# A change to a kernel

A Trainium2 kernel in raw Bass. Each change is traced through the code before it is run; then its result is given, and at the end why.

## The inputs

From the reference program:

~~~python
D_MODEL = 1024
BATCH = 1
SEQ = 128
DEPTH = 2
DEC_BATCH = 1
DEC_SEQ = 256
PAST_LEN = 128
F32 = jnp.float32
GRID_W = 64
N_HEADS = 8
N_KV_HEADS = 2
GQA_GROUP = N_HEADS // N_KV_HEADS
HEAD_DIM = 128
ATTN_W = N_HEADS * HEAD_DIM
KV_W = N_KV_HEADS * HEAD_DIM
WINDOW = 128
Q_BLOCK = 128
BAND = Q_BLOCK + 2 * WINDOW
ROPE_BASE = 10000.0
ROPE_PAIRS_PER_AXIS = HEAD_DIM // 4
D_RNN = 1024
LRU_BLOCKS = 16
LRU_BW = D_RNN // LRU_BLOCKS
LRU_C = 8.0
CONV_W = 4
CONV_LEFT = 2
N_EXPERTS = 16
N_GROUPS = 4
EXPERTS_PER_GROUP = N_EXPERTS // N_GROUPS
TOP_K = 2
D_EXPERT = 512
N_ADA = 6
EPS = 1e-6
IN_SPLITS = [ATTN_W, ATTN_W + KV_W, ATTN_W + 2 * KV_W, ATTN_W + 2 * KV_W + D_RNN,
             ATTN_W + 2 * KV_W + 2 * D_RNN, ATTN_W + 2 * KV_W + 2 * D_RNN + D_MODEL]
IN_COLS = ATTN_W + 2 * KV_W + 2 * D_RNN + 2 * D_MODEL
kernel_name = "hybrid_dit_prefix_swa_rglru_moe_step"
~~~

The reference program's inputs, by name, type and shape:

~~~text
x_prompt: float32 [1, 128, 1024]
x_sample: float32 [1, 256, 1024]
cache_k: float32 [1, 2, 128, 2, 128]
cache_v: float32 [1, 2, 128, 2, 128]
state_h: float32 [1, 2, 2, 1024]
c: float32 [1, 1024]
c_ctx: float32 [1024]
norm1_g: float32 [2, 1024]
norm2_g: float32 [2, 1024]
w_ada: float32 [2, 1024, 6144]
b_ada: float32 [2, 6144]
w_in: float32 [2, 1024, 5632]
conv_w: float32 [2, 4, 1024]
conv_b: float32 [2, 1024]
lru_wa: float32 [2, 2, 16, 64, 64]
lru_ba: float32 [2, 2, 1024]
lru_wx: float32 [2, 2, 16, 64, 64]
lru_bx: float32 [2, 2, 1024]
lru_lambda: float32 [2, 2, 1024]
attn_sink: float32 [2, 8]
w_attn_proj: float32 [2, 1024, 1024]
w_rnn_proj: float32 [2, 1024, 1024]
w_out: float32 [2, 1024, 1024]
router_w: float32 [1024, 16]
router_b: float32 [16]
w_gate_up: float32 [2, 16, 1024, 1024]
w_down: float32 [2, 16, 512, 1024]
final_norm_g: float32 [1024]
~~~

## The kernel

This version passes the check below. Parts that the changes do not touch are left out, as marked.

~~~python
import math
from contextlib import ExitStack
import numpy as np
import concourse.bass as bass
from concourse import mybir
F32 = mybir.dt.float32
F32R = mybir.dt.float32r
BF16 = mybir.dt.bfloat16
U32 = mybir.dt.uint32
I32 = mybir.dt.int32
ALU = mybir.AluOpType
ACT = mybir.ActivationFunctionType
AX = mybir.AxisListType
P = 128
D = 1024
KT = D // P
DEPTH = 2
CTX, LAT = 128, 256
T = CTX + LAT
TT = T // P
# ... lines 21 to 23 left out
LATK = LAT + P
NADA = 6
NE, NG, EG = 16, 4, 4
# ... lines 27 to 29 left out
SLOTS = 3
CAP = 128
# ... lines 32 to 34 left out
MORE = (2 * T - 1) // CAP
BLOCKS = NE + MORE
EVEN = BLOCKS + BLOCKS % 2
SEG = 3
CW = CTX + SEG + LAT
# ... lines 40 to 43 left out
W_IN_COL = {"q0": 0, "q1": 512, "kv": 1024, "xr0": 1536, "xr1": 2048, "gr0": 2560, "gr1": 3072,
            "ga0": 3584, "ga1": 4096, "gb0": 4608, "gb1": 5120}
ADA_FIRST = range(4)
ADA_START = (0, 2, 1, 3)
def chunk_order():
# ... lines 49 to 58 stand in the diff
                o += [(l, f"dn{e - 1}.{q}") for q in range(2)]
        o += [(l, f"dn{NE - 1}.{q}") for q in range(2)]
# ... lines 61 to 63 left out
SPOTS = 8
# ... lines 65 to 68 left out
def chunk_slots():
    last, slot_uses, spot_uses, out = [-1] * SPOTS, [0] * SLOTS, [0] * SPOTS, []
# ... lines 71 to 83 left out
SPLIT = [(kind, n) for kind in ("q", "xr", "gr", "ap", "rp", "wo") for n in range(KT)]
SPLIT_AT = {t: n for n, t in enumerate(SPLIT)}
EARLY = 3 * KT
AHEAD = 2
PAIRS_OF_PARTS = 3
# ... lines 89 to 96 stand in the diff
        o += [(l, "k", 0), (l, "k", 1), (l, "kvc", 0), (l, "vl", 0), (l, "vl", 1)]
        for h in range(HEADS):
# ... lines 99 to 101 left out
        for j in range(KT):
# ... lines 103 to 105 left out
            if j % 4 == 3:
                o.append((l, "ada", 6 + j // 4))
        for i in range(3 * KT):
            o.append((l, ("gr", "ga", "gb")[i // KT], i % KT))
            if i in (3, 7):
# ... lines 111 to 121 stand in the diff
    return o
RANK_AFTER = (2, 4)
def tran_order():
    o = [(0, "vec", 0)] + [(0, "mod", c) for c in ADA_START] + [(l, "vec", 0) for l in range(1, DEPTH)]
    o += [(l, "kc", 0) for l in range(DEPTH)]
    for l in range(DEPTH):
# ... lines 128 to 133 left out
        if l + 1 < DEPTH:
            o += [(l + 1, "mod", c) for c in ADA_FIRST[0:2]]
        for i in range(2 * TT):
            o.append((l, "h2", i))
# ... lines 138 to 146 stand in the diff
def build(nc, x_prompt, x_sample, cache_k, cache_v, state_h, c, c_ctx, norm1_g, norm2_g, w_ada, b_ada,
          w_in, conv_w, conv_b, lru_wa, lru_ba, lru_wx, lru_bx, lru_lambda, attn_sink, w_attn_proj,
# ... lines 149 to 151 left out
    with ctx:
# ... lines 153 to 160 left out
        def S(name):
            if name not in sems:
                sems[name] = ctx.enter_context(nc.semaphore(name))
            return sems[name]
# ... lines 165 to 183 left out
        before = con[:, 1024:1152]
        sumsel = con[:, 1152:1154]
# ... lines 186 to 190 left out
        num_c = con[:, 1193 + BLOCKS:1193 + BLOCKS + CAP]
# ... lines 192 to 206 left out
        pr = sb("pr", [P, 2, LATK])
        pt = sb("pt", [P, 2, LATK])
        smx = sb("smx", [P, 2, 8])
        tmp = sb("tmp", [P, 7, CW])
# ... lines 211 to 216 stand in the diff
        rw = sb("rw", [P, KT, 32])
# ... lines 218 to 221 left out
        ids_f = sb("ids_f", [P, BLOCKS])
        shift_k = sb("shift_k", [P, KVH, 2])
        rstd_c = sb("rstd_c", [P, TT])
        slot_gate = sb("slot_gate", [P, EVEN])
# ... lines 226 to 231 left out
        ids = sb("ids", [P, BLOCKS], U32)
# ... lines 233 to 235 left out
        grf = gr[:, :, :].rearrange("p k t -> p (k t)")
# ... lines 237 to 252 left out
        xgT_high, xgT_low = (gaf_r[:, i * 1024:(i + 1) * 1024] for i in range(2))
        actT_high, actT_low = (gaf_r[:, 2048 + i * 512:2560 + i * 512] for i in range(2))
        by_k = lambda flat, k: flat.rearrange("p (k c) -> p k c", k=k)
        def place(name, after, past=0, dt=F32):
# ... lines 257 to 280 left out
        hot_c = gbf_r[:, 0:6 * CAP].rearrange("p (i c) -> p i c", i=6)
        hot_b = gbf_r[:, 768:768 + 6 * EVEN].rearrange("p (i b) -> p i b", i=6)
        same_b = tmp[:, 4, 0:6 * EVEN].rearrange("p (i b) -> p i b", i=6)
# ... lines 284 to 289 stand in the diff
        G_pair, TB_pair, SB_pair = all_banks[:, 0:2, :], all_banks[:, 3:5, :], all_banks[:, 5:7, :]
        G, TB, SB, OB = banks[0:3], banks[3:5], banks[5:7], banks[7]
        sum_banks = [OB, TB[0], TB[1], G[2], SB[0], SB[1], G[0], G[1]]
# ... lines 293 to 298 left out
        def g_free(g):
            return S(f"gbank_read{G_AT[g] % 3}")
        def g_read(eng, g):
            eng.wait_ge(g_free(g), G_AT[g] // 3 + 1)
        def t_ready(eng, g):
            eng.wait_ge(S("tran_done"), T_AT[g] + 1)
            return TB[T_AT[g] % 2]
        def t_free(g):
            return S(f"tbank_read{T_AT[g] % 2}")
        def t_read(eng, g):
            eng.wait_ge(t_free(g), T_AT[g] // 2 + 1)
        def split_no(l, kind, n):
            return l * len(SPLIT) + SPLIT_AT[kind, n]
        def w_high_part(kind, n):
            at = SPLIT_AT[kind, n]
            return w_parts[at % PAIRS_OF_PARTS][0] if at < EARLY else late_high[at % LATE_HIGHS]
        def w_low_part(l, kind, n):
            at = SPLIT_AT[kind, n]
# ... lines 317 to 415 left out
        def _(pe):
# ... lines 417 to 421 left out
            def t_take(g):
                n = T_AT[g]
                if n >= 2:
                    pe.wait_ge(S(f"tbank_read{n % 2}"), n // 2)
                return TB[n % 2]
            def run_on(bank, times, width=512):
                for _ in range(times):
                    pe.matmul(bank[:, 0:width], ident, con[:, 256:256 + width], start=True, stop=True)
# ... lines 430 to 451 left out
            def modulation(l, cc):
                s = weights(l, f"ada{cc}")
                bank = g_take((l, "ada", cc))
                for k in range(KT):
                    g = 32 * (k % 4)
                    mm = pe.matmul(bank[g:g + 32, :], cpad[:, k, :], slot_kn(s)[:, k, :],
                                   start=(k < 4), stop=(k >= 4), tile_position=(0, g))
                mm.then_inc(S("gemm_done"), 1)
            def mod_sum(l, cc):
# ... lines 461 to 469 stand in the diff
                                 skip_group_check=True)
# ... lines 471 to 475 left out
            pe.transpose(OB[:, 0:16], crow[:, :], ident[0:16, 0:16]).then_inc(S("cond_tran"), 1)
            xs = grf[:, 0:3072].rearrange("p (t n) -> p t n", t=TT)
            def x_turned_in(t):
                pe.wait_ge(S(f"x_loaded{t}"), 16)
                for i in range(2):
# ... lines 481 to 483 left out
                    for k in range(4):
                        kk = i * 4 + k
# ... lines 486 to 495 left out
            def vectors_turned(l):
# ... lines 497 to 499 left out
                pe.transpose(bank[:, 128:192], vrow[0:64, l, 1, :], ident[0:64, 0:64]).then_inc(S("tran_done"), 1)
# ... lines 501 to 513 left out
            for l in range(DEPTH):
# ... lines 515 to 565 left out
                def scores(u):
# ... lines 567 to 577 left out
                    pe.matmul(SB[u % 2][:, LAT:LATK], q, kcT[:, l, g, :], start=True, stop=True,
                              skip_group_check=True).then_inc(S("scores_done"), 1)
                def probs_turned(u):
# ... lines 581 to 585 left out
                    mm.then_inc(S("tran_done"), 1)
# ... lines 587 to 600 left out
                for i in range(3 * KT):
# ... lines 602 to 614 left out
                    if i >= KT:
# ... lines 616 to 619 left out
                        for which, name in ((0, "gate_a"), (1, "gate_x")):
                            bank = g_take((l, name, n))
                            pe.matmul(bank[:, 0:CW], gatew[:, which, n % 2, :], xc[:, j, :],
# ... lines 623 to 629 stand in the diff
                    for k in range(KT):
                        g = 32 * (k % 4)
                        mm = pe.matmul(SB[0][g:g + 32, 0:2], rw[:, k, :], modT[:, 24 + k, :],
                                       start=(k < 4), stop=(k >= 4), tile_position=(0, g))
                    mm.then_inc(S("shift_logits"), 1)
                pe.wait_ge(S("att_split"), (l + 1) * HEADS)
                for name, high, low in (("ap", parts_r[:, 0], parts_r[:, 1]), ("rp", qT_r, gr_r),
                                        ("wo", parts_r[:, 0], parts_r[:, 1])):
                    for n in range(KT):
# ... lines 639 to 653 stand in the diff
                    pe.wait_ge(S("router_a"), l * KT + k + 1)
# ... lines 655 to 674 left out
                def h2_rows(i):
# ... lines 676 to 680 left out
                    pe.matmul(bank[:, :], rs[:, t * P:(t + 1) * P], shift_diag[:, min(t, 1), half * 512:(half + 1) * 512],
                              start=False, stop=True, skip_group_check=True).then_inc(S("tran_done"), 1)
                def rank():
# ... lines 684 to 690 left out
                    mm.then_inc(S("tran_done"), 1)
# ... lines 692 to 696 left out
                bank = t_take((l, "state", 0))
# ... lines 698 to 711 stand in the diff
                        for k in range(4):
                            kk = i * 4 + k
                            mm = pe.transpose(dst_banks[i][:, k * CAP:(k + 1) * CAP],
                                              xrows[0:CAP, kk * P:(kk + 1) * P], ident[0:CAP, 0:CAP])
# ... lines 716 to 730 left out
                def split_piece(name, out, high, low, q, pieces, low_ready):
# ... lines 732 to 744 left out
                                           start=False, stop=(q == pieces - 1 and k == 1))
# ... lines 746 to 758 stand in the diff
                    pe.wait_ge(S("xgT_high"), n + 1)
                    if e == 0:
                        done = G_AT[(l + 1, "ada", 3) if l + 1 < DEPTH else (l, "logits", 0)]
                        for b in range(2):
                            pe.wait_ge(S(f"gbank_read{b}"), len(range(b, done + 1, 3)))
                    for q in range(4):
                        split_piece(f"gu{e}", G, by_k(xgT_high, KT), by_k(xgT_low, KT), q, 4,
# ... lines 766 to 771 stand in the diff
                    for q in range(2):
                        split_piece(f"dn{e}", SB if e < NE - 1 else G, by_k(actT_high, 4), by_k(actT_low, 4), q, 2,
                                    (S("actT_low"), n + 1))
                def aturn(e):
                    n = l * NE + e
                    pe.wait_ge(S("act_ready"), n + 1)
# ... lines 778 to 793 stand in the diff
                pe.wait_ge(S("blocks_known"), l + 1)
# ... lines 795 to 871 left out
        def _(ac):
            chain = [0]
            def link(ins):
                chain[0] += 1
                ins.then_inc(S("act_chain"), 1)
                ac.wait_ge(S("act_chain"), chain[0])
# ... lines 878 to 892 left out
            ac.activation(cvec[:, :], OB[:, 0:16], ACT.Copy).then_inc(S("cvec_ready"), 1)
            ac.activation(tmp[:, 6, 0:16], OB[:, 0:16], ACT.Tanh, scale=0.5).then_inc(S("cond_tanh"), 1)
# ... lines 895 to 901 left out
            def ada_copy(l, cc):
                bank = g_ready(ac, (l, "ada", cc))
# ... lines 904 to 911 stand in the diff
            ada_copy(0, 0)
            rms(0)
            for cc in ADA_START[1:]:
                ada_copy(0, cc)
            ac.wait_ge(S("lam_abs"), 1)
            ac.activation(sp[:, 1, :, :], sp[:, 0, :, :], ACT.Exp, scale=-1.0).then_inc(S("lam_exp"), 1)
            for l in range(DEPTH):
                def high_part(at):
# ... lines 920 to 922 left out
                    if at >= EARLY + LATE_HIGHS:
                        ac.wait_ge(S("gemm_done"), G_AT[(l, *SPLIT[at - LATE_HIGHS])] + 1)
                    elif at > EARLY:
                        ac.wait_ge(S("gemm_done"), G_AT[(l, "gb", KT - 1)] + 1)
                    elif PAIRS_OF_PARTS <= at < EARLY:
                        ac.wait_ge(S("gemm_done"), G_AT[(l, *SPLIT[at - PAIRS_OF_PARTS])] + 1)
                    elif l == 0:
                        ac.wait_ge(S("tran_done"), T_AT[(DEPTH - 1, "kc", 0)] + 1)
                    ac.activation(w_high_part(kind, n), slot_kn(s)[:, :, n % 4 * P:(n % 4 + 1) * P], ACT.Copy)\
                        .then_inc(S("w_high"), 1)
                def modulated():
                    for k in range(KT):
                        if k % 4 == 0:
                            ac.wait_ge(S("first_mods"), 2 * l + k // 4 + 1)
# ... lines 937 to 944 left out
                def copy_out(g, dst, width):
                    bank = g_ready(ac, g)
                    ac.activation(dst, bank[:, 0:width], ACT.Copy).then_inc(g_free(g), 1)
# ... lines 948 to 1030 left out
                for i in range(3 * KT):
# ... lines 1032 to 1050 left out
                    else:
# ... lines 1052 to 1054 left out
                        ac.activation(dst[:, j, :], bank[:, 0:T], ACT.Tanh, scale=0.5).then_inc(g_free(g), 1)
# ... lines 1056 to 1066 left out
                def scaled(k):
                    g_read(ac, (l, "wo", k))
                    ac.activation(xc[:, k, CTX:T], xT[:, k, CTX:T], ACT.Copy, scale=modA[:, 1, k, 1:2])\
                        .then_inc(S("router_a"), 1)
                for at in range(EARLY, len(SPLIT)):
                    if at + AHEAD < len(SPLIT):
# ... lines 1073 to 1081 stand in the diff
                ac.wait_ge(S("rstd_known"), l + 1)
                ac.wait_ge(S("logits_turned"), l + 1)
                for t in range(TT):
                    ins = ac.activation(rt[:, 0, t, :], SB[0][:, t * NE:(t + 1) * NE], ACT.Exp, scale=rstd_c[:, t:t + 1])
# ... lines 1086 to 1089 left out
                for t in range(TT):
                    for i in range(2):
                        g = (l, "h2", t * 2 + i)
                        bank = t_ready(ac, g)
                        ac.activation(grf[:, t * 1024 + i * 512:t * 1024 + (i + 1) * 512], bank[:, :], ACT.Copy,
                                      scale=rstd_c[:, t:t + 1]).then_inc(t_free(g), 1)
                    for i in range(2):
                        t_read(ac, (l, "h2", t * 2 + i))
                    ac.dma_start(h2d[t * P:(t + 1) * P, :], grf[:, t * 1024:(t + 1) * 1024]).then_inc(S("h2_stored"), 16)
# ... lines 1099 to 1101 left out
                ac.activation(hrow[:, :], bank[0:16, 0:P], ACT.Copy).then_inc(t_free((l, "state", 0)), 1)
                t_read(ac, (l, "state", 0))
                ac.dma_start(new_h[0, l].rearrange("d (k p) -> (d k) p", p=P), hrow[:, :]).then_inc(S("state_stored"), 16)
                def piece_high(name, q):
                    p = PIECE_AT[(l, f"{name}.{q}")]
                    u, use, _ = CHUNK_SLOT[CHUNK_AT[(l, f"{name}.{q}")]]
                    ac.wait_ge(S(f"piece_loaded{u}"), 16 * (use + 1))
                    if p >= HIGHS:
                        ac.wait_ge(S("piece_used"), p - HIGHS + 1)
                    ac.activation(highs[p % HIGHS], spots[u], ACT.Copy).then_inc(S("piece_high"), 1)
                def copy_x(e):
                    n = l * NE + e
                    ac.wait_ge(S("x_turned"), n + 1)
                    ac.activation(xgT_high.rearrange("p (i n) -> p i n", i=2), TB_pair, ACT.Copy).then_inc(S("xgT_high"), 1)
# ... lines 1116 to 1121 stand in the diff
                def copy_act(e):
                    n = l * NE + e
                    ac.wait_ge(S("act_turned"), n + 1)
                    ac.activation(actT_high, OB[:, :], ACT.Copy).then_inc(S("actT_high"), 1)
                def copy_y(e):
# ... lines 1127 to 1130 left out
                    ac.activation(yo[e % 2].rearrange("p (i n) -> p i n", i=2), SB_pair, ACT.Copy).then_inc(S("y_copied"), 1)
                def store_y(e):
                    n = l * NE + e
                    ac.wait_ge(S("y_copied"), n + 1)
                    ac.dma_start(yd[e * CAP:(e + 1) * CAP, :], yo[e % 2][0:CAP, :]).then_inc(S(f"y_stored{e % 2}"), 16)
                def hold_y(i):
# ... lines 1137 to 1139 left out
                    ac.activation(held_high[i].rearrange("p (i n) -> p i n", i=2), (SB_pair, G_pair)[i], ACT.Copy,
                                  scale=slot_gate[:, e:e + 1]).then_inc(S("y_copied"), 1)
# ... lines 1142 to 1150 stand in the diff
                    if e < NE - 1:
                        piece_high(f"gu{e}", 3)
# ... lines 1153 to 1179 left out
                def one_more(b):
                    with ac.If(more > b):
# ... lines 1182 to 1187 left out
                        ac.activation(silu_t[0:CAP, :], G[0][0:CAP, :], ACT.Tanh, scale=0.5).then_inc(S(f"x_act{l}"), 1)
# ... lines 1189 to 1231 left out
        def _(ve):
            chain = [0]
            def link(ins):
                chain[0] += 1
                ins.then_inc(S("dve_chain"), 1)
                ve.wait_ge(S("dve_chain"), chain[0])
                return ins
# ... lines 1239 to 1252 left out
            for t in range(TT):
                for i in range(2):
                    ve.wait_ge(S("x_tran"), t * 2 + i + 1)
                    ve.tensor_copy(xT[:, i * 4:i * 4 + 4, t * P:(t + 1) * P],
                                   SB[i][:, :].rearrange("p (k c) -> p k c", k=4)).then_inc(S("x_taken"), 1)
# ... lines 1258 to 1261 left out
            def cached_keys():
                for l in range(DEPTH):
                    bank = t_ready(ve, (l, "kc", 0))
                    ve.tensor_copy(kcT[:, l, :, :], bank[:, 0:256].rearrange("p (g t) -> p g t", g=2))\
                        .then_inc(t_free((l, "kc", 0)), 1)
            def small_vectors(l):
                bank = t_ready(ve, (l, "vec", 0))
                ve.tensor_copy(vec[:, l, 0, 0:104], bank[:, 0:104])
                ve.tensor_copy(vec[:, l, 1, 0:64], bank[:, 128:192]).then_inc(t_free((l, "vec", 0)), 1)
# ... lines 1271 to 1276 left out
            def softplus():
# ... lines 1278 to 1291 left out
                ve.tensor_scalar(hb[:, 1, :, :], vec[:, :, 1, 16:32], 0.5, None, ALU.mult)
# ... lines 1293 to 1317 stand in the diff
                    small_vectors(0)
                    mod_add(0, 0)
# ... lines 1320 to 1323 left out
                if l == 0:
                    mod_add(0, 2)
                    ve.nop().then_inc(S("first_mods"), 1)
                    mod_add(0, 1)
                    mod_add(0, 3)
                    ve.nop().then_inc(S("first_mods"), 1)
# ... lines 1330 to 1344 left out
                def key_out(g):
# ... lines 1346 to 1352 left out
                    ins.then_inc(g_free((l, "k", g)), 1)
# ... lines 1354 to 1418 left out
                def scan(n):
# ... lines 1420 to 1434 left out
                    last = dst[:, CTX - 1:CTX] if d == 0 else dst[:, 0:1]
# ... lines 1436 to 1487 left out
                for n in range(KT):
                    low_part(EARLY + n + AHEAD)
                    bank = g_ready(ve, (l, "ap", n))
# ... lines 1491 to 1496 stand in the diff
                    g_read(ve, (l, "gb", n))
                    ve.scalar_tensor_tensor(gb[:, n, :], gb[:, n, :], 1.0, bank[:, 0:T], ALU.add, ALU.mult)\
                        .then_inc(g_free((l, "rp", n)), 1)
# ... lines 1500 to 1510 stand in the diff
                    bank = g_ready(ve, (l, "wo", n))
                    for st in range(2):
                        ins = ve.scalar_tensor_tensor(xT[:, n, STREAM[st]], bank[:, STREAM[st]], modA[:, 2, n, st:st + 1],
                                                      xT[:, n, STREAM[st]], ALU.mult, ALU.add)
# ... lines 1515 to 1522 stand in the diff
                    ins = ve.scalar_tensor_tensor(lpart[:, STREAM[st]], rs[:, STREAM[st]], bias_part[:, st:st + 1],
                                                  bank[:, STREAM[st]], ALU.mult, ALU.add)
                ins.then_inc(g_free((l, "logits", 0)), 1)
                ve.wait_ge(S("rms_turned"), l + 1)
                ve.reciprocal(rstd_c[:, :], SB[1][:, 0:TT]).then_inc(S("rstd_known"), 1)
# ... lines 1528 to 1544 left out
                r1 = lambda i: rt1[:, i, :]
# ... lines 1546 to 1569 left out
                p2 = lambda i: rt2[:, i, :, :]
# ... lines 1571 to 1577 left out
                expert, rank, share, first, over, row, blk = (p2(i) for i in range(2, 9))
# ... lines 1579 to 1590 left out
                ve.nop().then_inc(t_free((l, "rank", 0)), 1)
# ... lines 1592 to 1607 left out
                row_of = row.rearrange("p a (t c) -> p (a t) c", c=1).broadcast_to([P, 2 * TT, CAP])
                num_c_of = num_c.rearrange("p (i c) -> p i c", i=1).broadcast_to([P, 2 * TT, CAP])
                ve.tensor_tensor(hot_c, num_c_of, row_of, ALU.is_equal)
                link(ve.tensor_reduce(share, wide, AX.X, ALU.add))
# ... lines 1612 to 1617 stand in the diff
                link(ve.tensor_tensor(same_b, num_b_of, blk_of, ALU.is_equal))
                for pick in range(2):
                    ts = slice(pick * TT, (pick + 1) * TT)
                    ins = ve.tensor_tensor(hot_b[:, ts, :], same_b[:, ts, :], tok_of, ALU.mult)
# ... lines 1622 to 1636 stand in the diff
                        link(ve.tensor_scalar(e_tmp[0:1, :], e_upto[0:1, :], float(b), None, ALU.is_le))
                        link(ve.tensor_reduce(nrt[0:1, 0:1], e_tmp[0:1, :], AX.X, ALU.add))
                        link(ve.tensor_scalar(nri[0:1, 1 + b:2 + b], nrt[0:1, 0:1], float(NE - 1), None, ALU.min))
                    ve.nop().then_inc(S("blocks_known"), 1)
# ... lines 1641 to 1648 left out
                def places_of_rows():
# ... lines 1650 to 1654 left out
                    ve.nop().then_inc(S("places_known"), 1)
# ... lines 1656 to 1659 left out
                def piece_low(name, q):
                    p = PIECE_AT[(l, f"{name}.{q}")]
                    u = CHUNK_SLOT[CHUNK_AT[(l, f"{name}.{q}")]][0]
                    ve.wait_ge(S("piece_high"), p + 1)
                    ve.tensor_tensor(spots_low[u], spots[u], highs[p % HIGHS].bitcast(F32), ALU.subtract)\
                        .then_inc(S("piece_low"), 1)
                def x_low(e):
                    ve.wait_ge(S("xgT_high"), l * NE + e + 1)
                    halves_of = lambda flat: flat.rearrange("p (i n) -> p i n", i=2)
                    ve.tensor_tensor(halves_of(xgT_low), TB_pair, halves_of(xgT_high).bitcast(F32), ALU.subtract)\
                        .then_inc(S("xgT_low"), 1)
                def act_low(e):
                    ve.wait_ge(S("actT_high"), l * NE + e + 1)
                    ve.tensor_tensor(actT_low, OB[:, :], actT_high.bitcast(F32), ALU.subtract).then_inc(S("actT_low"), 1)
                def silu(e):
# ... lines 1675 to 1678 left out
                    link(ve.scalar_tensor_tensor(silu_t[0:CAP, :], silu_t[0:CAP, :], 1.0, G[0][0:CAP, :], ALU.add, ALU.mult))
# ... lines 1680 to 1685 stand in the diff
                    piece_low(f"gu{e}", 2)
# ... lines 1687 to 1691 left out
                        piece_low(f"dn{e - 1}", 1)
# ... lines 1693 to 1698 stand in the diff
                        places_of_rows()
# ... lines 1700 to 1724 left out
                def one_more(b):
                    with ve.If(more > b):
# ... lines 1727 to 1736 left out
                        low_of(more_high, more_low, SB_pair, slot_gate[:, NE + b:NE + b + 1]).then_inc(S(f"x_low{l}"), 1)
# ... lines 1738 to 1764 left out
        def _(po):
            po.memset(gatew[:, :, :, :], 0.0).then_inc(S("gatew_zero"), 1)
            po.wait_ge(S("gatew_zero"), 1)
            for l in range(DEPTH):
                for k in range(KT):
                    if k % 4 == 0:
                        po.wait_ge(S("first_mods"), 2 * l + k // 4 + 1)
                    po.wait_ge(S("xn_ready"), l * KT + k + 1)
                    po.tensor_scalar(hT[:, k, 0:CTX], hT[:, k, 0:CTX], modA[:, 0, k, 0:1],
                                     modT[:, k, 0:1], ALU.mult, ALU.add).then_inc(S("h_ready_p"), 1)
                for n, (d, j) in enumerate(PAIRS):
                    m = l * 16 + n
                    if m >= 2:
                        q = m - 2
                        po.wait_ge(S("gemm_done"), G_AT[(q // 16, "gate_x", q % 16)] + 1)
# ... lines 1780 to 1783 left out
                po.wait_ge(S("merged_ready"), (l + 1) * KT)
                for st in range(2):
# ... lines 1786 to 1788 left out
                    po.tensor_tensor(blocks, at_ident, shift, ALU.mult).then_inc(S("shift_placed"), 1)
# ... lines 1790 to 1793 left out
                po.wait_ge(S("ids_known"), l + 1)
                po.wait_ge(S("h2_stored"), (l + 1) * TT * 16)
# ... lines 1796 to 1805 stand in the diff
                po.wait_ge(S("places_known"), l + 1)
# ... lines 1807 to 1811 left out
                po.wait_ge(S("blocks_known"), l + 1)
                more = po.value_load(nri[0:1, 0:1], min_val=0, max_val=MORE)
                def one_more(b):
                    with po.If(more > b):
                        if b == 0:
                            po.wait_ge(S("piece_used"), (l + 1) * len(PIECES) // DEPTH)
                        else:
                            po.wait_ge(S(f"x_added{l}"), b)
# ... lines 1820 to 1825 left out
                if l + 1 < DEPTH:
                    po.wait_ge(S("first_mods"), 2 * l + 4)
                    po.wait_ge(S("group_added"), l * KT + 1)
                    po.tensor_copy(xc[:, :, T:T + 2], modT[:, 0:KT, :])
                    for k in range(KT):
                        po.wait_ge(S("group_added"), l * KT + k + 1)
# ... lines 1832 to 1837 left out
def shape_constants():
# ... lines 1839 to 1851 left out
    before = (i < j).astype(np.float32)
    sumsel = np.zeros((P, 2))
# ... lines 1854 to 1856 left out
    row = lambda v: np.tile(np.asarray(v, np.float32)[None, :], (P, 1))
# ... lines 1858 to 1861 left out
def kernel(**inputs):
# ... lines 1863 to 1866 left out
    for name in _INS:
        a = np.ascontiguousarray(inputs[name])
        arrays[f"in_{name}"] = a
        args.append(nc.dram_tensor(f"in_{name}", a.shape, mybir.dt.from_np(a.dtype), kind="ExternalInput").ap())
    a = shape_constants()
    arrays["shape_constants"] = a
    args.append(nc.dram_tensor("shape_constants", a.shape, F32, kind="ExternalInput").ap())
    for i, shape in enumerate(_OUTS):
        args.append(nc.dram_tensor(f"out_{i}", shape, F32, kind="ExternalOutput").ap())
# ... lines 1876 to 1878 left out
~~~

## The check

Each version is built for the chip and then run in the instruction-level simulator with its race detector on. The run must end, and the outputs must be finite and agree with the reference within bounds. A version can fail by a data race, a semaphore race, a deadlock, NaN or inf, wrong values, a read of memory that it has not written, or a refusal by the build. The simulator fills memory that was never written with NaN and refuses most reads of bytes that still belong to an earlier tile.

## Change 1, to the kernel above

~~~diff
--- before.py
+++ after.py
@@ -49,10 +49,12 @@
     o = [(0, f"ada{c}") for c in ADA_START]
     for l in range(DEPTH):
         o += [(l, n) for n in ("kv", "q0", "ada4", "q1", "ada5", "xr0", "ada6", "xr1", "ada7", "gr0", "ada8",
-                               "gr1", "ada9", "ga0", "ga1", "gb0", "gb1", "ap0", "ap1", "ada10", "rp0", "ada11",
-                               "rp1")]
-        nxt = [[(l + 1, f"ada{c}")] if l + 1 < DEPTH else [] for c in ADA_FIRST]
-        o += nxt[0] + [(l, "wo0")] + nxt[1] + [(l, "wo1")] + nxt[2] + nxt[3]
+                               "gr1", "ada9", "ga0", "ga1", "gb0", "gb1", "ap0", "ada10", "ap1")]
+        if l + 1 < DEPTH:
+            o += [(l, "ada11"), (l, "rp0"), (l + 1, "ada0"), (l, "rp1"), (l + 1, "ada1"), (l, "wo0"), (l, "wo1"),
+                  (l + 1, "ada2"), (l + 1, "ada3")]
+        else:
+            o += [(l, "rp0"), (l, "rp1"), (l, "ada11"), (l, "wo0"), (l, "wo1")]
         for e in range(NE):
             o += [(l, f"gu{e}.{q}") for q in range(4)]
             if e:
@@ -89,8 +91,9 @@
 LATE_HIGHS = 4
 UNITS = [(h, b) for h in range(HEADS) for b in range(3)]
 PAIRS = [(d, j) for j in range(KT) for d in range(2)]
-ADA_AFTER = {("ap", 7): (0, 10), ("rp", 3): (0, 11), ("rp", 7): (1, 0), ("wo", 3): (1, 1)}
-ADA_SUM_AFTER = {("rp", 0): (0, 10), ("rp", 4): (0, 11), ("wo", 0): (1, 0), ("wo", 4): (1, 1)}
+ADA_AFTER = [{("ap", 7): (0, 11), ("rp", 3): (1, 0), ("rp", 7): (1, 1)}, {("rp", 7): (1, 11)}]
+ADA_SUM_AFTER = [{("ap", 3): (0, 10), ("rp", 0): (0, 11), ("rp", 4): (1, 0), ("wo", 0): (1, 1)},
+                 {("ap", 3): (1, 10), ("wo", 0): (1, 11)}]
 def gemm_order():
     o = [(0, "ada", c) for c in ADA_START]
     for l in range(DEPTH):
@@ -111,11 +114,13 @@
                 o.append((l, "ada", 8 + i // 4))
             if i >= KT:
                 o += [(l, "gate_a", i - KT), (l, "gate_x", i - KT)]
+        o.append((l, "ada", 10))
         for kind in ("ap", "rp", "wo"):
             for n in range(KT):
                 o.append((l, kind, n))
-                if (kind, n) in ADA_AFTER and ADA_AFTER[kind, n][0] + l < DEPTH:
-                    o.append((l + ADA_AFTER[kind, n][0], "ada", ADA_AFTER[kind, n][1]))
+                if (kind, n) in ADA_AFTER[l]:
+                    layer, c = ADA_AFTER[l][kind, n]
+                    o.append((layer, "ada", c))
         o.append((l, "logits", 0))
         if l + 1 < DEPTH:
             o += [(l + 1, "ada", c) for c in (2, 3)]
@@ -138,9 +143,6 @@
             if i == RANK_AFTER[l]:
                 o.append((l, "rank", 0))
         o += [(l, "state", 0)]
-        o += [(l, "ids", 0)]
-        if l + 1 < DEPTH:
-            o += [(l + 1, "mod", c) for c in ADA_FIRST[2:4]]
     return o
 G_AT = {g: n for n, g in enumerate(gemm_order())}
 T_AT = {g: n for n, g in enumerate(tran_order())}
@@ -211,6 +213,7 @@
         gelu_t = tmp[:, 4:6, 0:T]
         a2 = tmp[:, 6, :]
         adap = tmp[:, :, :].rearrange("p i n -> p (i n)")[:, 0:1024].rearrange("p (i n) -> p i n", i=2)
+        ada_part = lambda cc: pr[:, :, :].rearrange("p i n -> p (i n)")[:, 0:512] if cc == 10 else adap[:, cc % 2, :]
         hlast = sb("hlast", [P, 16])
         hrow = crow[0:16, :]
         rb = sb("rb", [P, NE])
@@ -284,6 +287,8 @@
         hot_f = hot_c.bitcast(F32)
         shift_diag = gbf[:, 1024:3072].rearrange("p (s n) -> p s n", s=2)
         bias_part = pr[:, 1, 200:202]
+        first_rows = tmp[:, 6, 0:TT * CAP].rearrange("p (t c) -> p t c", t=TT)
+        h2_tile = [grf[:, t * 1024:(t + 1) * 1024] for t in range(TT)]
         gate_b = tmp[:, 5, 0:6 * EVEN].rearrange("p (i b) -> p i b", i=6)
         all_banks = ctx.enter_context(nc.psum_tensor("bank", [P, 8, 512], F32))
         banks = [all_banks[:, i, :] for i in range(8)]
@@ -461,9 +466,16 @@
                 g_read(pe, (l, "ada", cc))
                 bank = t_take((l, "mod", cc))
                 for j in range(4):
-                    mm = pe.matmul(bank[:, 2 * j:2 * j + 2], adap[:, cc % 2, j * P:(j + 1) * P], sumsel,
+                    mm = pe.matmul(bank[:, 2 * j:2 * j + 2], ada_part(cc)[:, j * P:(j + 1) * P], sumsel,
                                    start=(j == 0), stop=(j == 3), skip_group_check=True)
                 mm.then_inc(S("tran_done"), 1)
+            def late_mod_sum(l, cc):
+                g_read(pe, (l, "ada", cc))
+                bank = SB[cc % 2]
+                for j in range(4):
+                    mm = pe.matmul(bank[:, 2 * j:2 * j + 2], ada_part(cc)[:, j * P:(j + 1) * P], sumsel,
+                                   start=(j == 0), stop=(j == 3), skip_group_check=True)
+                mm.then_inc(S("late_mods"), 1)
             def square_sum(src, k, cols, count):
                 pe.wait_ge(S("sq_ready"), count)
                 return pe.matmul(OB[:, cols], ones[:, :], src[:, k, cols], start=(k == 0), stop=(k == KT - 1),
@@ -623,7 +635,9 @@
                                       start=True, stop=True).then_inc(S("gemm_done"), 1)
                     if i >= 1:
                         attend(i - 1)
+                modulation(l, 10)
                 attend(3 * KT - 1)
+                run_on(SB[0], 1)
                 def shift_logits():
                     pe.wait_ge(S("exp_done"), (l + 1) * len(UNITS))
                     t_read(pe, (l, "mod", 7))
@@ -639,15 +653,16 @@
                         if n == 0 and name == "rp":
                             pe.wait_ge(S("rnn_ready"), (l + 1) * KT)
                         if n == 0 and name == "wo":
+                            run_on(SB[1], 1)
                             pe.wait_ge(S("merged_ready"), (l + 1) * KT)
                         split_product(l, name, n, high, low)
                         if n and name == "wo":
                             square_sum(gr, n - 1, slice(0, T), sq_base + n)
                         if (name, n) == ("rp", 0):
                             shift_logits()
-                        for plan, do in ((ADA_SUM_AFTER, mod_sum), (ADA_AFTER, modulation)):
-                            if (name, n) in plan and plan[name, n][0] + l < DEPTH:
-                                do(l + plan[name, n][0], plan[name, n][1])
+                        for plan, do in ((ADA_SUM_AFTER[l], mod_sum), (ADA_AFTER[l], modulation)):
+                            if (name, n) in plan:
+                                do(*plan[name, n])
                 logits = g_take((l, "logits", 0))
                 def raw_logits(k):
                     pe.wait_ge(S("router_p"), l * KT + k + 1)
@@ -698,14 +713,25 @@
                 pe.wait_ge(S("hlast_ready"), (l + 1) * 16)
                 pe.transpose(bank[0:16, 0:P], hlast[:, :], ident).then_inc(S("tran_done"), 1)
                 run_on(SB[1], 1 if l + 1 < DEPTH else 3)
-                bank = t_take((l, "ids", 0))
+                pe.wait_ge(S("first_rows"), l + 1)
+                for b in range(2):
+                    pe.wait_ge(S(f"tbank_read{b}"), len(range(b, T_AT[(l, "state", 0)] + 1, 2)))
+                for i in range(2):
+                    for k in range(4):
+                        kk = i * 4 + k
+                        for t in range(TT):
+                            mm = pe.matmul(TB[i][:, k * CAP:(k + 1) * CAP], h2_tile[t][:, kk * P:(kk + 1) * P], first_rows[:, t, :],
+                                           start=(k == 0 and t == 0), stop=(t == TT - 1), skip_group_check=True)
+                mm.then_inc(S("x_turned"), 1)
                 pe.wait_ge(S("hot_ready"), l + 1)
                 for i in range(6):
-                    mm = pe.matmul(bank[0:CAP, 0:EVEN], hot_c[:, i, :], hot_b[:, i, :], start=(i == 0), stop=(i == 5))
-                mm.then_inc(S("tran_done"), 1)
+                    mm = pe.matmul(SB[0][0:CAP, 0:EVEN], hot_c[:, i, :], hot_b[:, i, :], start=(i == 0), stop=(i == 5),
+                                   skip_group_check=True)
+                mm.then_inc(S("ids_turned"), 1)
                 pe.wait_ge(S("gates_placed"), l + 1)
                 for i in range(6):
-                    mm = pe.matmul(OB[0:CAP, 0:EVEN], hot_f[:, i, :], gate_b[:, i, :], start=(i == 0), stop=(i == 5))
+                    mm = pe.matmul(OB[0:CAP, 0:EVEN], hot_f[:, i, :], gate_b[:, i, :], start=(i == 0), stop=(i == 5),
+                                   skip_group_check=True)
                 mm.then_inc(S("gates_turned"), 1)
                 def turn_rows(e, xrows, x_done, dst_banks):
                     for i in range(2):
@@ -746,13 +772,9 @@
                     mm.then_inc(S("piece_used"), 1)
                 def xturn(e):
                     n = l * NE + e
-                    pe.wait_ge(S(f"row_gathered{e % 2}"), 16 * (l * NE // 2 + e // 2 + 1))
-                    if e == 0:
-                        for b in range(2):
-                            last = T_AT[(l + 1, "mod", 3) if l + 1 < DEPTH else (l, "ids", 0)]
-                            pe.wait_ge(S(f"tbank_read{b}"), len(range(b, last + 1, 2)))
-                    else:
-                        pe.wait_ge(S("xgT_low"), n)
+                    gathers = l * NE // 2 + e // 2 + 1 if e % 2 else l * (NE // 2 - 1) + e // 2
+                    pe.wait_ge(S(f"row_gathered{e % 2}"), 16 * gathers)
+                    pe.wait_ge(S("xgT_low"), n)
                     turn_rows(e, xg[e % 2], S("x_turned"), TB)
                 def gu(e):
                     n = l * NE + e
@@ -766,6 +788,8 @@
                                     (S("xgT_low"), n + 1))
                 def dn(e):
                     n = l * NE + e
+                    if e == 0 and l + 1 < DEPTH:
+                        pe.wait_ge(S("late_mods_read"), 2)
                     if n >= 1 and e < NE - 1:
                         pe.wait_ge(S("y_copied"), n)
                     pe.wait_ge(S("actT_high"), n + 1)
@@ -778,16 +802,13 @@
                     for k in range(4):
                         mm = pe.transpose(OB[:, k * CAP:(k + 1) * CAP], act[0:CAP, k * P:(k + 1) * P], ident[0:CAP, 0:CAP])
                     mm.then_inc(S("act_turned"), 1)
-                if l + 1 < DEPTH:
-                    mod_sum(l + 1, 2)
-                    mod_sum(l + 1, 3)
-                run_on(SB[1], 2)
-                xturn(0)
-                run_on(SB[1], 1)
                 for e in range(NE):
                     gu(e)
                     if e + 1 < NE:
                         xturn(e + 1)
+                    if e == 0 and l + 1 < DEPTH:
+                        late_mod_sum(l + 1, 2)
+                        late_mod_sum(l + 1, 3)
                     if e >= 1:
                         dn(e - 1)
                     aturn(e)
@@ -904,8 +925,11 @@
                 n = l * 12 + cc
                 if n >= 2:
                     m = n - 2
-                    ac.wait_ge(S("tran_done"), T_AT[(m // 12, "mod", m % 12)] + 1)
-                ac.activation(adap[:, cc % 2, :], bank[:, :], ACT.Copy).then_inc(g_free((l, "ada", cc)), 1)
+                    if (m // 12, "mod", m % 12) in T_AT:
+                        ac.wait_ge(S("tran_done"), T_AT[(m // 12, "mod", m % 12)] + 1)
+                    else:
+                        ac.wait_ge(S("late_mods"), m % 12 - 1)
+                ac.activation(ada_part(cc), bank[:, :], ACT.Copy).then_inc(g_free((l, "ada", cc)), 1)
             def rms(n):
                 ac.wait_ge(S("ss_done"), n + 1)
                 ac.activation(rs, OB[:, 0:T], ACT.Sqrt, bias=EPS, scale=1.0 / D).then_inc(S("rms_ready"), 1)
@@ -1073,9 +1097,10 @@
                         high_part(at + AHEAD)
                     if SPLIT[at][0] == "wo" and SPLIT[at][1]:
                         scaled(SPLIT[at][1] - 1)
-                    ahead, cc = ADA_AFTER.get(SPLIT[at], (DEPTH, 0))
-                    if l + ahead < DEPTH:
-                        ada_copy(l + ahead, cc)
+                    if at == EARLY:
+                        ada_copy(l, 10)
+                    if SPLIT[at] in ADA_AFTER[l]:
+                        ada_copy(*ADA_AFTER[l][SPLIT[at]])
                 scaled(KT - 1)
                 rms(2 * l + 1)
                 ac.activation(smx[:, 0, 7:8], ones[:, 0:1], ACT.Exp)
@@ -1116,6 +1141,8 @@
                 def tanh_g(e):
                     n = l * NE + e
                     ac.wait_ge(S("piece_used"), PIECE_AT[(l, f"gu{e}.3")] + 1)
+                    if e == 0:
+                        ac.wait_ge(S("h2_stored"), (l + 1) * TT * 16)
                     if n:
                         ac.wait_ge(S("act_ready"), n)
                     ac.activation(silu_t[0:CAP, :], G[0][0:CAP, :], ACT.Tanh, scale=0.5).then_inc(S("silu_tanh"), 1)
@@ -1142,9 +1169,10 @@
                 def scale_rows(t):
                     ac.wait_ge(S(f"back{t}"), 32 * (l + 1))
                     ac.activation(yg[t][0], yg[t][0], ACT.Copy, scale=gates[:, 0, t:t + 1]).then_inc(S("rows_scaled"), 1)
-                for q in range(3):
-                    piece_high("gu0", q)
+                piece_high("gu0", 0)
+                piece_high("gu0", 1)
                 copy_x(0)
+                piece_high("gu0", 2)
                 for e in range(NE):
                     if e >= 1:
                         copy_act(e - 1)
@@ -1293,25 +1321,29 @@
                 ve.wait_ge(S("router_loaded"), 48)
                 link(ve.tensor_scalar(nsink[:, :, :], sinkb[:, :, :], -1.0, None, ALU.mult))
             def mod_add(l, cc):
-                bank = t_ready(ve, (l, "mod", cc))
+                mods_added(l, cc, t_ready(ve, (l, "mod", cc)), t_free((l, "mod", cc)), T_AT[(l, "mod", cc)] // 2 + 1)
+            def late_mod_add(l, cc):
+                ve.wait_ge(S("late_mods"), cc - 1)
+                mods_added(l, cc, SB[cc % 2], S("late_mods_read"), cc - 1)
+            def mods_added(l, cc, bank, read, count):
                 b = v_ada(l, cc * 4, cc * 4 + 4)
                 pair = bank[:, 0:8].rearrange("p (j s) -> p j s", s=2)
                 ve.tensor_tensor(modT[:, cc * 4:cc * 4 + 4, 0], pair[:, :, 0], b, ALU.add)
                 ve.tensor_tensor(modT[:, cc * 4:cc * 4 + 4, 1], pair[:, :, 1], b, ALU.add)\
-                    .then_inc(t_free((l, "mod", cc)), 1)
+                    .then_inc(read, 1)
                 kk = 4 * (cc % 2)
                 m = modT[:, cc * 4:cc * 4 + 4, :]
                 if cc // 2 in (1, 4):
-                    t_read(ve, (l, "mod", cc))
+                    ve.wait_ge(read, count)
                     g0 = 88 if cc // 2 == 1 else 96
                     g = vec[:, l, 0, g0 + kk:g0 + kk + 4]
                     for st in range(2):
                         link(ve.scalar_tensor_tensor(modA[:, cc // 8, kk:kk + 4, st], m[:, :, st], 1.0, g, ALU.add, ALU.mult))
                 elif cc // 2 == 2:
-                    t_read(ve, (l, "mod", cc))
+                    ve.wait_ge(read, count)
                     link(ve.tensor_scalar(modA[:, 2, kk:kk + 4, :], m, 0.5, None, ALU.mult))
                 elif cc // 2 == 5:
-                    t_read(ve, (l, "mod", cc))
+                    ve.wait_ge(read, count)
                     link(ve.tensor_copy(modA[:, 3, kk:kk + 4, :], m))
             for l in range(DEPTH):
                 if l == 0:
@@ -1491,6 +1523,8 @@
                     g_read(ve, (l, "ga", n))
                     ve.scalar_tensor_tensor(ga[:, n, :], ga[:, n, :], 1.0, bank[:, 0:T], ALU.add, ALU.mult)\
                         .then_inc(g_free((l, "ap", n)), 1)
+                    if n == 4:
+                        mod_add(l, 10)
                 for n in range(KT):
                     low_part(EARLY + KT + n + AHEAD)
                     bank = g_ready(ve, (l, "rp", n))
@@ -1500,11 +1534,10 @@
                     g_read(ve, (l, "rp", n))
                     link(ve.tensor_tensor(ga[:, n, :], ga[:, n, :], gb[:, n, :], ALU.add))
                     halves(parts_r[:, 0, n, :], parts_r[:, 1, n, :], ga[:, n, :]).then_inc(S("merged_ready"), 1)
-                    if n in (1, 5):
-                        mod_add(l, 10 + n // 4)
-                    if n == 2:
-                        ve.wait_ge(S("shift_logits"), l + 1)
-                        link(ve.tensor_copy(bias_part, SB[0][:, 0:2]))
+                    if n == 1 and l + 1 < DEPTH:
+                        mod_add(l, 11)
+                    if n == 5 and l + 1 < DEPTH:
+                        mod_add(l + 1, 0)
                 for n in range(KT):
                     if n + AHEAD < KT:
                         low_part(EARLY + 2 * KT + n + AHEAD)
@@ -1515,8 +1548,10 @@
                     ins.then_inc(g_free((l, "wo", n)), 1)
                     g_read(ve, (l, "wo", n))
                     ve.tensor_tensor(gr[:, n, :], xT[:, n, :], xT[:, n, :], ALU.mult).then_inc(S("sq_ready"), 1)
-                    if n in (1, 5) and l + 1 < DEPTH:
-                        mod_add(l + 1, n // 4)
+                    if n == 1:
+                        mod_add(*((l + 1, 1) if l + 1 < DEPTH else (l, 11)))
+                ve.wait_ge(S("shift_logits"), l + 1)
+                link(ve.tensor_copy(bias_part, SB[0][:, 0:2]))
                 bank = g_ready(ve, (l, "logits", 0))
                 ve.wait_ge(S("rms_ready"), 2 * l + 2)
                 for st in range(2):
@@ -1612,6 +1647,13 @@
                 link(ve.tensor_tensor(blk, first, share, ALU.mult))
                 link(ve.tensor_tensor(blk, blk, over, ALU.add))
                 link(ve.tensor_tensor(blk, blk, expert, ALU.add))
+                is_first, place_1, place_of = p2(1), p2(0), r1(2)
+                link(ve.tensor_scalar(is_first, blk, 0.0, None, ALU.is_equal))
+                link(ve.scalar_tensor_tensor(place_1, row, 1.0, is_first, ALU.add, ALU.mult))
+                link(ve.tensor_tensor(place_of, place_1[:, 0, :], place_1[:, 1, :], ALU.add))
+                for t in range(TT):
+                    ins = ve.tensor_scalar(first_rows[:, t, :], num_c, 1.0, place_of[:, t:t + 1], ALU.add, ALU.is_equal)
+                ins.then_inc(S("first_rows"), 1)
                 blk_of = blk.rearrange("p a (t c) -> p (a t) c", c=1).broadcast_to([P, 2 * TT, EVEN])
                 num_b_of = con[:, 1193:1193 + EVEN].rearrange("p (i c) -> p i c", i=1).broadcast_to([P, 2 * TT, EVEN])
                 tok_of = tokid.rearrange("p (t c) -> p t c", c=1).broadcast_to([P, TT, EVEN])
@@ -1622,15 +1664,6 @@
                 ins.then_inc(S("hot_ready"), 1)
                 gate_of = gates[:, :, :].rearrange("p a (t c) -> p (a t) c", c=1).broadcast_to([P, 2 * TT, EVEN])
                 ve.tensor_tensor(gate_b, same_b, gate_of, ALU.mult).then_inc(S("gates_placed"), 1)
-                bank = t_ready(ve, (l, "ids", 0))
-                ve.tensor_copy(ids[0:CAP, :], bank[0:CAP, 0:BLOCKS]).then_inc(S("ids_known"), 1)
-                ve.tensor_copy(ids_f[0:CAP, :], bank[0:CAP, 0:BLOCKS]).then_inc(t_free((l, "ids", 0)), 1)
-                ve.wait_ge(S("gates_turned"), l + 1)
-                ve.tensor_copy(slot_gate[:, :], OB[:, 0:EVEN]).then_inc(S("slot_gates"), 1)
-                if l + 1 < DEPTH:
-                    mod_add(l + 1, 2)
-                    mod_add(l + 1, 3)
-                    ve.nop().then_inc(S("first_mods"), 2)
                 def count_more():
                     link(ve.tensor_copy(nri[0:1, 0:1], e_upto[0:1, NE - 1:NE]))
                     for b in range(MORE):
@@ -1680,6 +1713,11 @@
                     ve.scalar_tensor_tensor(act[0:CAP, :], silu_t[0:CAP, :], 0.5, G[1][0:CAP, :], ALU.mult, ALU.mult)\
                         .then_inc(S("act_ready"), 1)
                 piece_low("gu0", 0)
+                ve.wait_ge(S("ids_turned"), l + 1)
+                ve.tensor_copy(ids[0:CAP, :], SB[0][0:CAP, 0:BLOCKS]).then_inc(S("ids_known"), 1)
+                ve.tensor_copy(ids_f[0:CAP, :], SB[0][0:CAP, 0:BLOCKS])
+                ve.wait_ge(S("gates_turned"), l + 1)
+                ve.tensor_copy(slot_gate[:, :], OB[:, 0:EVEN]).then_inc(S("slot_gates"), 1)
                 piece_low("gu0", 1)
                 x_low(0)
                 for e in range(NE):
@@ -1693,6 +1731,10 @@
                     if e + 1 < NE:
                         piece_low(f"gu{e + 1}", 0)
                     silu(e)
+                    if e == 0 and l + 1 < DEPTH:
+                        late_mod_add(l + 1, 2)
+                        late_mod_add(l + 1, 3)
+                        ve.nop().then_inc(S("first_mods"), 2)
                     if e == 2:
                         count_more()
                     if e == 4:
@@ -1796,10 +1838,9 @@
                 def gather(dst, idx, sem):
                     po.indirect_dma_start(out=dst, out_offset=None, in_=h2d[:, :],
                                           in_offset=bass.IndirectOffsetOnAxis(ap=idx, axis=0)).then_inc(sem, 16)
-                for e in range(NE):
+                for e in range(1, NE):
                     n = l * NE + e
-                    if e >= 2:
-                        po.wait_ge(S("x_turned"), n - 1)
+                    po.wait_ge(S("x_turned"), max(n - 1, l * NE + 1))
                     gather(xg[e % 2][0:CAP, :], ids[0:CAP, e:e + 1], S(f"row_gathered{e % 2}"))
                 for b in range(2):
                     po.wait_ge(S(f"y_stored{b}"), 16 * (l + 1) * SENT // 2)
~~~

### Trace

1. Hunks in diff order.
- `chunk_order`: `ada10`, `ada11` and next-layer `ada` chunks move; layer 1 differs.
- `ADA_AFTER`, `ADA_SUM_AFTER`: become per-layer lists.
- `gemm_order`: `ada 10` before `ap 0`.
- `tran_order`: drops `ids` and the `(l+1, mod, 2..3)` entries.
- New views: `ada_part` (`pr` for cc 10), `first_rows` (`tmp[:,6]`), `h2_tile` (`grf`).
- PE: `late_mod_sum` into `SB[cc % 2]`; `modulation(l, 10)` before the last `attend`; `run_on` on SB[0] and SB[1]; block 0 by one-hot matmul into TB; ids into SB[0]; `xturn(0)` removed; `dn(0)` waits `late_mods_read`.
- ACT: `ada_copy` wait and timing, `tanh_g` wait, `piece_high`/`copy_x` order.
- DVE: `mods_added`, `mod_add` places, `bias_part` read moved, `first_rows`, ids copies moved, late adds.
- Pool: gathers start at e=1.

2. Weight slots. With three slots, are chunks freed before reuse? Layer 0 runs gb0, gb1, ap0, ada10, ap1, ada11, rp0, ada(1,0), rp1, ada(1,1), wo0, wo1. In plain rotation ada10 takes gb0's slot, consumed by gb product 3. ada11 takes ap0's, consumed by ap 3, and is needed after ap 7. ada(1,0) takes ap1's, needed after rp 3. wo0 takes ada(1,0)'s, needed around rp 6. Layer 1's ada11 takes ap1's, needed after rp 7. Load order and use order form no cycle. The slot assignment body is left out.

3. GEMM banks. The order is `ada10, ap0..ap7, ada11, rp0..`. PE issues `modulation(l, 10)` after the gate loop and before any `ap`, matching. Layer 0 then has ada11 after ap7, (1,0) after rp3, (1,1) after rp7; ACT copies at the same `SPLIT` keys. Layer 1 has (1,11) after rp7 in all three places. Numbers agree.

4. Transposer order. Sums in layer 0: 10 after ap3, 11 after rp0, (1,0) after rp4, (1,1) after wo0. DVE adds: ap n=4, rp n=1, rp n=5, wo n=1, in that order. Layer 1: 10 after ap3, 11 after wo0, added at wo n=1. The visible `tran_order` puts (l+1, 0..1) after the hidden mods of layer l. Each add follows a sum that PE issues no later than that product, so DVE cannot stall PE in a cycle.

5. `adap` reuse. (1,0): n=12, m=10, waits mod(0,10); cc 8 was the last reader of half 0, earlier still. (1,1): m=11, the last reader of half 1. (1,2): m=12, (1,3): m=13, both in `T_AT`. Layer 1 cc 4: m=14 is not in `T_AT`, so `late_mods >= 2 - 1 = 1`; cc 5: `>= 2`. `late_mods` is incremented twice in the kernel, since only l=0 calls `late_mod_sum`. Exact.

6. Does `ada_part(10)` collide in `pr`? Flat 0:512 is `pr[:,0,0:384]` and `pr[:,1,0:128]`; `bias_part` is `pr[:,1,200:202]`, outside. But unit 23 uses row 1, so its probabilities must have been read by then. ACT reaches `if at == EARLY: ada_copy(l, 10)` only after its own attention work and `high_part(EARLY + 2)`. Whether that work includes taking unit 23's turned probabilities stands in omitted lines. This stays the main uncertainty.

7. `run_on(SB[0], 1)` after `attend(23)`: SB[0] held unit 22's scores. Turning unit 23's probabilities needs its exp, later on ACT than unit 22's; the exact wait is omitted. `run_on(SB[1], 1)` at wo 0 follows `shift_logits`, which waits `exp_done` for all units. That one closes in print.

8. `bias_part` read moved past the `wo` loop. Does PE overwrite SB[0] between rp 0 and then? Printed PE lines write G, OB, TB and SB[1]. The router's turned logits go to SB[0], but follow the logits partial that DVE writes after this read. Some router lines are omitted; nothing printed breaks it.

9. Block 0. Does PE see complete `grf`? It waits `first_rows` and both `tbank_read` counts through `state`; the h2 evacuations increment those on completion, and each TB use needed its predecessor read. So all six h2 halves have landed and TB is free. `start=(k == 0 and t == 0)`: the Trainium skill on PSUM says a first matmul clears the bits of the whole bank for its quadrants, so k=1, t=0 overwrites and t=1,2 add. M is 128, all quadrants. Two banks, each started once.

10. Values. Output is features by slots, `[128, CAP]` at `k*CAP`, the same layout as `turn_rows`. `place_of` is row+1 where `blk` is 0, else 0; `num_c + 1` is at least 1, so absent tokens never match. A token's two picks are different experts, so the sum holds one place. Unfilled slots give zero instead of a gathered row; their gate is zero. `tmp[:,6,0:384]` fits in 387. `p2(0)`, `p2(1)` and `r1(2)` liveness is in omitted lines; the named live ones are 2 to 8.

11. Is `grf` overwritten early? `silu_t` evidently needs it: `tanh_g(0)` waits `piece_used` for gu0.3, later on PE than the one-hot matmuls, and `h2_stored` at (l+1)*48, the full total of all three stores.

12. ids in SB[0]. ACT's logit Exp read SB[0] before routing, which `hot_ready` follows. DVE reads ids, `ids_f`, then `slot_gate` from OB, then `x_low(0)`. `late_mod_sum(1, 2)` overwrites SB[0] after gu0, which waited `xgT_low`, incremented later on that strict-FIFO engine. OB is rewritten by `aturn(0)` behind `act_ready`, later again.

13. Deadlock walk. PE: one-hot, ids, gates, gu0. ACT: pieces 0,1, `copy_x(0)`, piece 2. DVE: piece_low 0, ids, gates, piece_low 1, `x_low(0)`. No wait points backward. Then `xturn(1)` waits gather 1, which waits `ids_known`, `h2_stored` and `x_turned >= l*16+1`; all are met. `late_mod_sum` follows, `aturn(0)` waits `silu(0)`, DVE then does the late adds, and `dn(0)` in trip e=1 waits 2 of them. It closes.

14. Gather counts. Odd: l*8 + e//2 + 1, so e=1 gives 1, e=15 gives 8. Even: l*7 + e//2, so e=2 gives 1, e=14 gives 7, layer 1 e=2 gives 8. For e=3 Pool waits `x_turned >= l*16+2`, which frees xg[1]. Right.

15. `first_mods`: 1+1, then a nop of 2, making 4; Pool asks 2*0+4. The late adds wait their own `late_mods_read` before modA, and linked ops precede the nop. Delay only.

16. Longer life of the `tmp` rows 0..2 holding ada (1,2..3): printed writers in that window use rows 4, 5 and 6, `silu_t` is guarded as grf, and both xg slots were formerly gathered while the old sums could still be reading. `act`'s place is omitted.

17. Weighing: counts, banks, order and values agree throughout. The riskiest new access is ACT's write of `pr` for cc 10 against unit 23's transposes; its protection is partly unseen. Second is the late SB[0] reuse, closed by the `xgT_low` wait. No printed line yields a failure; the forecast is a pass.

Verdict before the run: it passes the check (chance of passing: 70 in 100).

### Result

The version passed the check. It also gave the right result on a Trainium2 chip.

## Why change 1 passed

A near version failed with a data race:

~~~text
PsumBankConflict: PSUM bank conflict (core 0): DVE READ(bank) and the earlier PE WRITE(bank) both use PSUM bank 7, partitions 0-31, and nothing orders them: the earlier instruction is PE instruction #1864 and engine DVE is only synchronized with PE instructions through #1858.
Prior Instruction I-3295 :  PE Matmult out=[dt.float32@bank_set+3584:[[4096, 128], [1, 22]]] in=[dt.float32@tmp_set+2045:[[2709, 128], [1, 22]], dt.float32@gb_r_55_set+640:[[3072, 128], [1, 128]]] start_tensor_calc=False stop_tensor_calc=True tile_size=(128, 128) tile_position=(0, 0)  update:S[gates_turned]++1
[cut]
~~~

From that version to this one:

~~~diff
--- before.py
+++ after.py
@@ -726,5 +726,5 @@
                 pe.wait_ge(S("hot_ready"), l + 1)
                 for i in range(6):
-                    mm = pe.matmul(OB[0:CAP, 64:64 + EVEN], hot_c[:, i, :], hot_b[:, i, :], start=(i == 0), stop=(i == 5),
+                    mm = pe.matmul(SB[0][0:CAP, 0:EVEN], hot_c[:, i, :], hot_b[:, i, :], start=(i == 0), stop=(i == 5),
                                    skip_group_check=True)
                 mm.then_inc(S("ids_turned"), 1)
@@ -1142,4 +1142,6 @@
                     n = l * NE + e
                     ac.wait_ge(S("piece_used"), PIECE_AT[(l, f"gu{e}.3")] + 1)
+                    if e == 0:
+                        ac.wait_ge(S("h2_stored"), (l + 1) * TT * 16)
                     if n:
                         ac.wait_ge(S("act_ready"), n)
@@ -1713,6 +1715,6 @@
                 piece_low("gu0", 0)
                 ve.wait_ge(S("ids_turned"), l + 1)
-                ve.tensor_copy(ids[0:CAP, :], OB[0:CAP, 64:64 + BLOCKS]).then_inc(S("ids_known"), 1)
-                ve.tensor_copy(ids_f[0:CAP, :], OB[0:CAP, 64:64 + BLOCKS])
+                ve.tensor_copy(ids[0:CAP, :], SB[0][0:CAP, 0:BLOCKS]).then_inc(S("ids_known"), 1)
+                ve.tensor_copy(ids_f[0:CAP, :], SB[0][0:CAP, 0:BLOCKS])
                 ve.wait_ge(S("gates_turned"), l + 1)
                 ve.tensor_copy(slot_gate[:, :], OB[:, 0:EVEN]).then_inc(S("slot_gates"), 1)
~~~

The easiest place to break was the pair of small matmul groups after block 0: ids, then gates. PE increments `ids_turned` and goes on to the six gate matmuls into `OB`, waiting only for `gates_placed`. DVE, released by `ids_turned`, may be copying the ids while those matmuls write. What keeps this right is `pe.matmul(SB[0][0:CAP, 0:EVEN], hot_c[:, i, :], ...`, with both ids copies reading `SB[0]`. That is bank 5; `OB` is bank 7.

The near version put the ids in `OB[0:CAP, 64:64 + EVEN]`, in columns apart from the gates but in the same bank. Its message names a DVE bank read against PE #1864, a matmul in bank 7 that updates `gates_turned`. DVE was synchronised only through #1858, six instructions earlier, which fits the last ids matmul with the six gate matmuls after it. The reader is likely an ids copy, since it stands before the `gates_turned` wait; the message does not name it. The diff between the two versions also adds the `h2_stored` wait to `tanh_g`; that wait is on ACT and orders nothing in bank 7.

The deciding rule is in the message and in the Trainium skill's PSUM page: two engines may not use one bank and quadrant at once, even in disjoint columns. The `slot_gate` read of `OB` stays safe behind `ve.wait_ge(S("gates_turned"), l + 1)`.

The trace in hindsight. The forecast was right. Step 12 came nearest the deciding point: it follows the ids in SB[0] and "`slot_gate` from OB", and rightly closes the later overwrites by `xgT_low` and `act_ready`. It never asks what PE writes while DVE copies the ids, which is the overlap the near version failed on; the separate banks close it.

Step 17 ranks the `pr` write first and the later SB[0] reuse second, so the real risk is missing there. Steps 6, 7, 8, 10 and 16 rest partly on left-out lines. The pass settles the doubt about `pr` in step 6 for the simulator; the correct chip run is consistent with it but proves no ordering.

To carry over. When a small matmul result is moved to another PSUM bank, list what PE writes after the increment that releases the reader, and check that none of it falls in the reader's bank and quadrant before a further wait that covers the read (here `gates_placed` does not). Disjoint columns do not help.
